# A change to a kernel

A Trainium2 kernel in Tile. Each change is traced through the code before it is run; then its result is given, and at the end why.

## The inputs

From the reference program:

~~~python
D_MODEL = 2048
BATCH = 1
SEQ = 128
DEPTH = 1
DEC_BATCH = 1
DEC_SEQ = 512
PAST_LEN = 128
GRID_W = 64
MLA_HEADS = 8
QK_NOPE = 128
QK_ROPE = 64
V_HEAD = 128
Q_LORA = 512
KV_LORA = 256
MLA_WIDTH = MLA_HEADS * V_HEAD
ROPE_AXIS_FREQS = QK_ROPE // 4
ROPE_THETA = 10000.0
Q_BLOCK = 128
RWKV_HEADS = 16
RWKV_HEAD = 64
RWKV_WIDTH = RWKV_HEADS * RWKV_HEAD
DECAY_LORA = 64
ICLR_LORA = 64
GATE_LORA = 128
MIX_WIDTH = MLA_WIDTH + RWKV_WIDTH
OFF_KV = Q_LORA
OFF_KR = OFF_KV + KV_LORA
OFF_RW = OFF_KR + QK_ROPE
RW_COLS = 3 * RWKV_WIDTH + DECAY_LORA + ICLR_LORA + GATE_LORA
IN_COLS = OFF_RW + RW_COLS
D_FF = ((8 * D_MODEL + 3 * 256 - 1) // (3 * 256)) * 256
LN_EPS = 1e-5
RMS_EPS = 1e-6
GN_EPS = 64e-5
ALPHA = (2.0 * DEPTH) ** 0.25
BETA = (8.0 * DEPTH) ** -0.25
kernel_name = "hymba_mla_rwkv7_flow_step"
F32 = jnp.float32
~~~

The reference program's inputs, by name, type and shape:

~~~text
x_prompt: float32 [1, 128, 2048]
x_sample: float32 [1, 512, 2048]
cache_ckv: float32 [1, 1, 128, 256]
cache_krope: float32 [1, 1, 128, 64]
state_wkv_fwd: float32 [1, 1, 16, 64, 64]
state_wkv_bwd: float32 [1, 1, 16, 64, 64]
c: float32 [1, 2048]
c_ctx: float32 [2048]
w_mod: float32 [1, 2048, 12288]
b_mod: float32 [1, 12288]
w_in: float32 [1, 2048, 4160]
q_norm_g: float32 [1, 512]
kv_norm_g: float32 [1, 256]
w_uq: float32 [1, 512, 1536]
w_uk: float32 [1, 256, 1024]
w_uv: float32 [1, 256, 1024]
tok_shift_mu: float32 [1, 3328]
w0_fwd: float32 [1, 1024]
w_up_fwd: float32 [1, 64, 1024]
a0_fwd: float32 [1, 1024]
a_up_fwd: float32 [1, 64, 1024]
w0_bwd: float32 [1, 1024]
w_up_bwd: float32 [1, 64, 1024]
a0_bwd: float32 [1, 1024]
a_up_bwd: float32 [1, 64, 1024]
g_up: float32 [1, 128, 1024]
k_k: float32 [1, 1024]
k_a: float32 [1, 1024]
r_k: float32 [1, 1024]
gn_g: float32 [1, 1024]
gn_b: float32 [1, 1024]
w_out: float32 [1, 2048, 2048]
ln1_g: float32 [1, 2048]
ln1_b: float32 [1, 2048]
w_ffn_gate: float32 [1, 2048, 5632]
w_ffn_up: float32 [1, 2048, 5632]
w_ffn_down: float32 [1, 5632, 2048]
ln2_g: float32 [1, 2048]
ln2_b: float32 [1, 2048]
~~~

## The kernel

This version passes the check below. Parts that the changes do not touch are left out, as marked.

~~~python
import math
from contextlib import ExitStack
import concourse.bass as bass
import concourse.tile as tile
from concourse import mybir
from concourse._compat import with_exitstack
F32 = mybir.dt.float32
F32R = mybir.dt.float32r
AF = mybir.ActivationFunctionType
ALU = mybir.AluOpType
AX = mybir.AxisListType
PSUM = bass.MemoryType.PSUM
P = 128
NS = 512
NP = 128
NT = NS + NP
HN = NT // 2
D = 2048
KT = D // P
FF = 5632
NFF = FF // P
NPAIR = 8
C = 64
NCH = NT // C
NWIN = 33
ALPHA = 2.0 ** 0.25
LN_EPS = 1e-5
RMS_EPS = 1e-6
GN_EPS = 64e-5
EXPH = math.exp(-0.5)
VEC = {}
# ... lines 32 to 36 left out
NV = _off
CST = {}
# ... lines 39 to 43 left out
NC_ = _off
N_S = 12
N_E = 3
N_W = 6
HSC = 1.2
N_RAW = 4
N_WS = 2
N_F = 63
N_Q = 4
N_R = 10
class Tensor:
    def __init__(self, eng):
        self.eng, self.now = eng, 0.0
    def matmul(self, out, lhsT, rhs, start, stop):
        n = 1
        for s in rhs.shape[1:]:
            n *= s
        k, m = lhsT.shape[0], lhsT.shape[-1]
        if rhs.dtype == F32R and n >= 256:
            t = n
        else:
            t = 4 * max(n, 16) * (0.25 if m <= 32 and n > 64 else 0.7 if m <= 32 else 0.8 if m <= 64 else 1.0)
        self.now += t / 2400.0
        self.eng.matmul(out, lhsT, rhs, start=start, stop=stop)
    def transpose(self, out, x, ident):
        self.now += 0.11
        self.eng.transpose(out, x, ident)
class Job:
    def __init__(self, gen, rank):
        self.gen, self.rank, self.ready, self.done, self.result = gen, rank, 0.0, False, None
class Jobs:
    def __init__(self, pe):
        self.pe, self.live = pe, []
    def spawn(self, gen, rank):
        job = Job(gen, rank)
        job.ready = self.pe.now
        self.live.append(job)
        return job
# ... lines 82 to 95 left out
    def run(self, until=None):
        while self.live and not (until and until.done):
            self.step()
@with_exitstack
def step_kernel(ctx: ExitStack, tc: tile.TileContext, a: dict, o: dict, upto: int = 99, npairs: int = NPAIR, dbg=None):
    nc = tc.nc
    V, A, G, DMA = nc.vector, nc.scalar, nc.gpsimd, nc.sync
    T = Tensor(nc.tensor)
    cp = ctx.enter_context(tc.tile_pool(name="cp", bufs=1))
    sctx = ExitStack()
    sp = sctx.enter_context(tc.tile_pool(name="sp", bufs=1))
    acc_ps = sctx.enter_context(tc.tile_pool(name="accps", bufs=2, space=PSUM))
    m_ps = sctx.enter_context(tc.tile_pool(name="mps", bufs=3, space=PSUM))
    dram = ctx.enter_context(tc.tile_pool(name="dram", bufs=1, space=bass.MemoryType.DRAM))
    uid = [0]
    def nm(s):
        uid[0] += 1
        return f"{s}_{uid[0]}"
    def tile_(name, n, tag, bufs, dtype=F32):
        return sp.tile([P, n], dtype, tag=tag, name=nm(name), bufs=bufs)
    rctx = ExitStack()
    rp = rctx.enter_context(tc.tile_pool(name="rp", bufs=1))
    def rtile(name, n, tag, bufs, dtype=F32):
        return rp.tile([P, n], dtype, tag=tag, name=nm(name), bufs=bufs)
    def slot(name, dtype=F32):
        return rtile(name, NT, "s", N_S, dtype)
    def edge(name):
        return tile_(name, 644, "e", N_E)
    def half(name):
        return rtile(name, HN, "h", 1)
    def half5(name):
        return rtile(name, 512, "h5", 4)
    def small(name, n=16):
        return tile_(name, n, "sm", 16)
    def acc():
        return acc_ps.tile([P, 2, 512], F32, tag="acc", name=nm("acc"))
    def mps():
        return m_ps.tile([P, 512], F32, tag="m", name=nm("m"))
    def xps():
        return m_ps.tile([P, 512], F32, tag="x", name=nm("x"), bufs=1)
    vec = cp.tile([P, NV], F32, name="vec")
    DMA.dma_start(out=vec, in_=a["vecs"])
    cst = sp.tile([P, NC_], F32, name="cst")
    DMA.dma_start(out=cst, in_=a["consts"])
    def vcol(name, i=0, n=1):
        return vec[:, VEC[name][0] + i: VEC[name][0] + i + n]
    def con(name):
        return cst[:, CST[name][0]: CST[name][0] + CST[name][1]]
    ident = con("ident")
    mhalf = cp.tile([P, 16], F32, name="mhalf")
    G.memset(mhalf, -0.5)
    def tt(eng, out, x, y, op):
        eng.tensor_tensor(out=out, in0=x, in1=y, op=op)
    def ts(eng, out, x, s1, s2=None, op0=ALU.mult, op1=ALU.add):
        if s2 is None:
            eng.tensor_scalar(out=out, in0=x, scalar1=s1, scalar2=None, op0=op0)
        else:
            eng.tensor_scalar(out=out, in0=x, scalar1=s1, scalar2=s2, op0=op0, op1=op1)
    def stt(out, x, s, y, op0, op1):
        V.scalar_tensor_tensor(out=out, in0=x, scalar=s, in1=y, op0=op0, op1=op1)
    def act(out, x, f, bias=0.0, scale=1.0):
        A.activation(out, x, f, bias=bias, scale=scale)
    def derived(name, src, n, s1, s2):
        t = cp.tile([P, n], F32, name=name)
        ts(V, t, src, s1, s2)
        return t
# ... lines 162 to 167 left out
    def load_raw(src):
        raw = tile_("raw", 512, "raw", N_RAW)
        DMA.dma_start(out=raw, in_=src)
        return raw
    def split_w(r):
        hi = tile_("whi", 512, "whi", N_WS, F32R)
        lo = tile_("wlo", 512, "wlo", N_WS, F32R)
        A.copy(hi, r)
        tt(V, lo, r, hi.bitcast(F32), ALU.subtract)
        return hi, lo
    def split_x(x, mk, n=NT):
        hi, lo = mk("xh", F32R), mk("xl", F32R)
        A.copy(hi[:, :n], x)
        tt(V, lo[:, :n], x, hi[:, :n].bitcast(F32), ALU.subtract)
        return hi, lo
    def mm3(ps, w, cols, x, first, last):
        (wh, wl), (xh, xl) = w, x
        for i, (ww, xx) in enumerate(((wh, xh), (wh, xl), (wl, xh))):
            for h in range(2):
                T.matmul(ps[:, h, :HN], ww[:, cols: cols + P], xx[:, h * HN: h * HN + HN],
                         start=first and i == 0, stop=last and i == 2)
            yield 0.0
    def granule(ps, w, g, xs):
        for k in range(4):
            kt = g * 4 + k
            yield from mm3(ps, w, k * P, xs[kt], kt == 0, kt == len(xs) - 1)
    class Weights:
        def __init__(self, srcs):
            self.srcs = iter(srcs)
            self.raw, self.ahead = None, None
            self.get()
            self.get()
        def get(self):
            w, self.ahead = self.ahead, None if self.raw is None else split_w(self.raw)
            src = next(self.srcs, None)
            self.raw = None if src is None else load_raw(src)
            return w
    def big(ps, ws, xs):
        for g in range(len(xs) // 4):
            yield from granule(ps, ws.get(), g, xs)
    def tiles(srcs, n, g0=0):
        return (src[g0 + g] for src in srcs for g in range(n))
    def run(gen):
        for _ in gen:
            pass
    def pv(ps):
        return ps[:, :, :HN]
    def sv(s):
        return s[:, :NT].rearrange("p (h n) -> p h n", h=2)
    mod = cp.tile([P, 96, 2], F32, name="mod")
    def wmod_chunk(n, bank=xps):
        ps = bank()
        raw = [load_raw(a["w_mod"][n, kt]) for kt in range(2)]
# ... lines 221 to 230 left out
        p2 = bank()
# ... lines 232 to 241 left out
        yield 0.5
    def mcol(kind, kt, cond):
        return mod[:, kind * 16 + kt, cond: cond + 1]
    def modulate(x, h, mk, ks, kc, kt):
        ts(V, h[:, :NS], x[:, :NS], mcol(kc, kt, 0), mcol(ks, kt, 0))
        ts(V, h[:, NS:NT], x[:, NS:NT], mcol(kc, kt, 1), mcol(ks, kt, 1))
        return split_x(h[:, :NT], mk)
    hctx = ExitStack()
    hp = hctx.enter_context(tc.tile_pool(name="hp", bufs=1))
    ct = hp.tile([P, KT, 2], F32, name="ct")
    DMA.dma_start(out=ct, in_=a["cT"])
    cs = hp.tile([P, KT, 32], F32, name="cs")
    G.memset(cs, 0.0)
    ctt = hp.tile([P, KT, 2], F32, name="ctt")
    act(ctt, ct, AF.Tanh, scale=0.5)
    ts(V, ctt, ctt, 0.5, 0.5)
    tt(V, cs[:, :, 0:2], ctt, ct, ALU.mult)
    def hslot(name, dtype=F32):
        return hp.tile([P, NT], dtype, tag="hs", name=nm(name), bufs=32)
    rkv_d = [[dram.tile([P, NT], F32, name=f"rkv{i}{j}") for j in range(3)] for i in range(npairs)]
    att_d = [dram.tile([P, NT], F32, name=f"att{j}") for j in range(7)]
    mix_d = [dram.tile([P, NT], F32, name=f"mix{j}") for j in range(16)]
    x2_d = [dram.tile([P, NT], F32, name=f"xx{j}") for j in range(16)]
# ... lines 265 to 278 left out
    xw, xa, xl = (rp.tile([P, NT], F32R, name=n) for n in ("xw", "xa", "xl"))
    sg_d = dram.tile([P, NT], F32, name="sg_d")
# ... lines 281 to 288 left out
        for f, ps in ((0, ps0), (1, ps1)):
# ... lines 290 to 305 left out
        act(t, t, AF.Tanh, scale=0.5)
# ... lines 307 to 328 left out
    def rows(h):
        return slice(64 * h, 64 * h + 64)
    def ch(t):
        return t.rearrange("p (c t) -> p c t", t=C)
    def cc(e):
        return slice(e * C, e * C + C)
    def hrow(h):
        return rows(1 - h)
    def wide(name):
        return rtile(name, 2 * NT, "w", N_W).rearrange("p (c b t) -> p c b t", b=2, t=C)
    def h10(t):
        return t.rearrange("p (c t) -> p c t", t=32)
    nd_bufs = [rp.tile([P, 512], F32, name=f"nd{i}") for i in range(1)]
    u_bufs = [rp.tile([P, NT], F32, name=f"uf{i}") for i in range(1)]
# ... lines 343 to 387 left out
        def d32(lhs, rhs):
            ps = mps()
            for e, b in blocks:
                pr = slice(32 * b, 32 * b + 32)
                T.matmul(ps[pr, 32 * e: 32 * e + 32], lhs(pr, e, b), rhs[pr, e, :], start=True, stop=True)
            return h10(ps[:, :HN])
# ... lines 394 to 405 left out
        ps = mps()
# ... lines 407 to 410 left out
        for lo, hi in lohi:
# ... lines 412 to 419 left out
        for lo, hi in lohi:
# ... lines 421 to 423 left out
    SPL = ((0, 384), (384, 256))
    def stat_cols(sq, rhs, n, bank=mps):
        ps = bank()
        for c in range(5):
            T.matmul(ps[:, c * n: c * n + n], sq[:, c * P: c * P + P], rhs, start=True, stop=True)
        return ps
    def spread(st, n, ps2=None):
        outs = []
        w_ = P // n
        for q, (c0, w) in enumerate(SPL):
            ps = mps() if ps2 is None else ps2[:, q, :]
            for j in range(w // P):
                c = c0 // P + j
                for e in range(n):
                    lhs = st[:, c * n + e: c * n + e + 1].broadcast_to([P, w_])
                    T.matmul(ps[w_ * e: w_ * e + w_, j * P: j * P + P], lhs, ident, start=True, stop=True)
            outs.append(ps)
        return outs
    def rpow(src, n, eps, scale, floor=False):
        st = small("st")
        if floor:
            ts(V, st[:, :n], src, eps, None, ALU.max)
        else:
            ts(V, st[:, :n], src, scale, eps)
        rt = small("rt")
        tt(G, rt[:, :n], st[:, :n], mhalf[:, :n], ALU.pow)
        return rt
    def nat(d, j):
        h = j if d == 0 else 1 - j
        return slice(h * HN, h * HN + HN)
    def view(t, d, j):
        v = t[:, nat(d, j)]
        return v if d == 0 else v[:, ::-1]
    def rwkv_load(i):
        sh = {"carry": rtile("cy", 2 * C, "cy", 1)}
        raw = load_raw(a["lora"][i])
        lw = sh["lw"] = rtile("lw", 512, "lw", 1, F32R)
        A.copy(lw, raw)
        for r_, c_ in ((slice(64, 128), slice(0, 256)), (slice(0, 64), slice(256, 512))):
# ... lines 463 to 468 left out
        act(kk, k, AF.Square, scale=vcol("kk", i))
# ... lines 470 to 473 left out
        for (c0, w), ps in zip(SPL, spread(rn, 2)):
# ... lines 475 to 478 left out
    HV = [slice(0, HN), slice(HN, NT)]
# ... lines 480 to 497 left out
        act(ld, ld, AF.Exp, scale=-1.0)
# ... lines 499 to 574 left out
    EG = ((0, 4), (4, 4), (8, 2))
    AFTER = {(0, 0): ("next", "next", "next", "next", "carry"), (0, 1): ("next", "final", "next", "next", "carry"),
# ... lines 577 to 579 left out
        def lanes(t, h, e):
            return t[rows(h), e: e + 6: 5, h, :]
        def lane2(t, h):
            return t[rows(h), :2 * C].rearrange("p (d v) -> p d v", v=C)
# ... lines 584 to 651 left out
    def rwkv_bonus(i, sh):
        r, v, ks = (sh[n] for n in ("r", "v", "ks"))
        stt(ks, ks, vcol("rk", i), r, ALU.mult, ALU.mult)
        yield HOP["p"]
        for hs in HV:
            ps = mps()
            T.matmul(ps[:, :HN], con("blk"), ks[:, hs], start=True, stop=True)
            tt(V, ks[:, hs], ps[:, :HN], v[:, hs], ALU.mult)
            yield HOP["bank"]
    def rwkv_post(i, sh):
        ks, y = sh["ks"], sh["y"]
# ... lines 663 to 665 left out
        DMA.dma_start(out=sg, in_=sg_d)
        for hs in HV:
            ps = mps()
            T.matmul(ps[:, :HN], con("cen"), y[:, hs], start=True, stop=True)
            act(ysq[:, hs], ps[:, :HN], AF.Square)
            V.tensor_copy(y[:, hs], ps[:, :HN])
            yield HOP["bank"]
        yield HOP["x"]
        ss = stat_cols(ysq, con("blk2"), 2)
        rn = rpow(ss[:, :10], 10, GN_EPS, 1.0 / 64)
        yield HOP["pow"]
        for (c0, w), ps in zip(SPL, spread(rn, 2)):
            tt(V, y[:, c0: c0 + w], y[:, c0: c0 + w], ps[:, :w], ALU.mult)
        act(y, y, AF.Identity, bias=vcol("gnb", i), scale=vcol("gng", i))
        tt(G, y, y, ks, ALU.add)
        for hs in HV:
            ps = mps()
            T.matmul(ps[:, :HN], gw, sg[:, hs], start=True, stop=True)
            tt(V, y[:, hs], y[:, hs], ps[:, :HN], ALU.mult)
            yield HOP["bank"]
        DMA.dma_start(out=mix_d[8 + i], in_=y)
    def rwkv():
        def start(i):
            while done["pair"] <= i:
                yield 1.0
            sh = yield from rwkv_load(i)
            u = yield from rwkv_decays(i, 0, sh)
            return sh, u
        def beside_first(i, sh, last):
            if last:
                yield from rwkv_post(*last)
            return sh, (yield from rwkv_decays(i, 1, sh))
        def beside_second(i, sh):
            yield from rwkv_bonus(i, sh)
            if i + 1 < npairs:
                return (yield from start(i + 1))
# ... lines 702 to 715 left out
    def wmods():
        for n in range(8, 24):
            yield from wmod_chunk(n)
    HOP = {"load": 4.0, "pow": 3.2, "bank": 0.3, "vr": 1.0, "nk": 2.0, "pr": 2.0, "gram": 0.3, "inv": 15.0, "d32": 1.0,
           "d32b": 1.6, "d64": 1.2, "x": 0.7, "s": 0.8, "p": 1.3}
    HOP = {k: v * HSC for k, v in HOP.items()}
# ... lines 722 to 733 left out
    if upto < 3:
        jobs.run()
        order.close()
        if dbg and "rw" in dbg:
            t = edge("dbg")
            DMA.dma_start(out=t[:, :NT], in_=mix_d[8])
            DMA.dma_start(out=dbg["rw"], in_=t[:, :NT])
        rctx.close()
        return
    SCALE = 1.0 / math.sqrt(192.0)
    actx = ExitStack()
    wctx = ExitStack()
    ap_ = actx.enter_context(tc.tile_pool(name="ap", bufs=1, reuse_waits="tile"))
    def aslot(name, dtype=F32):
        return ap_.tile([P, NT], dtype, tag="as", name=nm(name), bufs=29)
    def rms(j0, n, gname, width):
        raw = []
        ssum = aslot("ssum")
        for j in range(n):
            t = aslot("araw")
            DMA.dma_start(out=t, in_=att_d[j0 + j])
            raw.append(t)
            if j == 0:
                act(ssum, t, AF.Square)
            else:
                q = aslot("q2")
                act(q, t, AF.Square)
                tt(G, ssum, ssum, q, ALU.add)
        yield 5.0
# ... lines 763 to 766 left out
        for j in range(n):
            for (c0, w), ps in zip(SPL, pss):
                stt(raw[j][:, c0: c0 + w], raw[j][:, c0: c0 + w], vcol(gname, j), ps[:, :w], ALU.mult, ALU.mult)
        return raw
    def attention():
        qn = [split_x(t, aslot) for t in (yield from rms(0, 4, "qg", 512))]
# ... lines 773 to 775 left out
        for j in range(2):
            DMA.dma_start(out=o["ckv"][j], in_=ckv[j][:, NS:NT])
            hi, lo = cpr[:, 256 * j: 256 * j + 128], cpr[:, 256 * j + 128: 256 * j + 256]
            A.copy(hi, ckv[j][:, NS:NT])
            tt(V, lo, ckv[j][:, NS:NT], hi.bitcast(F32), ALU.subtract)
            DMA.dma_start(out=ckv[j][:, NS:NT], in_=a["ckv_c"][:, j, :])
            cks.append(split_x(ckv[j], aslot))
        cosn, sinn = aslot("cos"), aslot("sin")
        DMA.dma_start(out=cosn[:, :NS], in_=a["rope"][0])
        DMA.dma_start(out=sinn[:, :NS], in_=a["rope"][1])
        def rope(x):
            ps = mps()
            T.matmul(ps, con("rot"), x[:, :NS], start=True, stop=True)
            t = aslot("rp")
            tt(V, t[:, :NS], ps, sinn[:, :NS], ALU.mult)
            tt(G, x[:, :NS], x[:, :NS], cosn[:, :NS], ALU.mult)
            tt(V, x[:, :NS], x[:, :NS], t[:, :NS], ALU.add)
        krs = aslot("krs")
        DMA.dma_start(out=krs, in_=att_d[6])
        DMA.dma_start(out=o["krope"], in_=krs[0:64, NS:NT])
        krp = cosn[:, NS:NT]
        A.copy(krp, krs[:, NS:NT])
        DMA.dma_start(out=krs[:, NS:NT], in_=a["kr_c"])
        yield 6.0
        rope(krs)
# ... lines 801 to 803 left out
        def uq():
            ps = acc()
            w = aw.get()
            for k in range(4):
                yield from mm3(ps, w, k * P, qn[k], k == 0, k == 3)
            q = aslot("q")
            act(sv(q), pv(ps), AF.Copy, scale=SCALE)
            return q
        def keys(hd):
            wh, wl = aw.get()
            ps = acc()
            for k in range(2):
                yield from mm3(ps, (wh, wl), k * P, cks[k], k == 0, k == 1)
            kT = aslot("kT")
            A.copy(sv(kT), pv(ps))
            pk = mps()
            for out, wo, swap in ((pk[:, :P], 0, False), (pk[:, P:2 * P], 256, True)):
                n = 0
                for k in range(2):
                    xh, xl_ = cpr[:, 256 * k: 256 * k + 128], cpr[:, 256 * k + 128: 256 * k + 256]
                    for w, x in ((wh, xh), (wh, xl_), (wl, xh)):
                        w = w[:, wo + k * P: wo + k * P + P]
                        l, m = (x, w) if swap else (w, x)
                        T.matmul(out, l, m, start=n == 0, stop=n == 5)
                        n += 1
            kpv = ap_.tile([P, 2 * P], F32, tag="kpv", name=nm("kpv"), bufs=2)
            A.copy(kpv, pk[:, :2 * P])
            vS = aslot("vS")
            pvv = acc()
            for q, (c0, w_) in enumerate(SPL):
                for c in range(w_ // P):
                    kc = c0 // P + c
                    n = 0
                    for k in range(2):
                        for x, w in ((cks[k][0], wh), (cks[k][1], wh), (cks[k][0], wl)):
                            T.matmul(pvv[:, q, c * P: c * P + P], x[:, kc * P: kc * P + P],
                                     w[:, 256 + k * P: 256 + k * P + P], start=n == 0, stop=n == 5)
                            n += 1
                    yield 0.0
            for q, (c0, w_) in enumerate(SPL):
                A.copy(vS[:, c0: c0 + w_], pvv[:, q, :w_])
            return kT, kpv, vS
        def softmax(ps, p):
            sm = small("smx")
            V.tensor_reduce(out=sm[:, 0:1], in_=ps, op=ALU.max, axis=AX.XY, negate=True)
            A.activation(p, ps, AF.Exp, bias=sm[:, 0:1], scale=1.0, accum_out=sm[:, 1:2])
            V.reciprocal(sm[:, 2:3], sm[:, 1:2])
            return sm[:, 2:3]
        heads = {}
        def prepare(hd):
            if hd % 2 == 0:
                qr = yield from uq()
                yield 0.6
                rope(qr)
            else:
                qr = heads[hd - 1]["qr"]
            q = yield from uq()
            kT, kpv, vS = yield from keys(hd)
            heads[hd] = dict(q=q, qr=qr, kT=kT, kpv=kpv, vS=vS, out=aslot("att"))
        def scores(hd, qb):
            hh, rr = heads[hd], rows(hd % 2)
            qs = slice(qb * P, qb * P + P)
            ps = acc()
            for hf in range(2):
                hs = slice(hf * HN, hf * HN + HN)
                T.matmul(ps[:, hf, :HN], hh["q"][:, qs], hh["kT"][:, hs], start=True, stop=False)
                T.matmul(ps[:, hf, :HN], hh["qr"][rr, qs], krs[rr, hs], start=False, stop=True)
                yield 0.0
            p = aslot("P")
            rc = softmax(pv(ps), sv(p))
            ts(G, p, p, rc, 0.0)
            return p
        def prompt(hd):
            hh, rr = heads[hd], rows(hd % 2)
            ps = mps()
            T.matmul(ps[:, :P], hh["q"][:, NS:NT], hh["kpv"][:, :P], start=True, stop=False)
            T.matmul(ps[:, :P], hh["qr"][rr, NS:NT], krp[rr, :], start=False, stop=True)
            p = ap_.tile([P, 2 * P], F32, tag="pp", name=nm("pp"), bufs=2)
            rc = softmax(ps[:, :P].unsqueeze(1), p[:, :P].unsqueeze(1))
            ts(G, p[:, :P], p[:, :P], rc, 0.0)
            yield AH["soft"]
            ps = mps()
# ... lines 886 to 889 left out
            T.matmul(ps[:, :P], hh["kpv"][:, P:2 * P], p[:, P:2 * P], start=True, stop=True)
            A.copy(hh["out"][:, NS:NT], ps[:, :P])
        def values(hd, qb, p):
            hh = heads[hd]
            qs = slice(qb * P, qb * P + P)
            pt = aslot("PT")
            pp = acc()
            for h_, (c0, w) in enumerate(SPL):
                for c in range(w // P):
                    T.transpose(pp[:, h_, c * P: c * P + P], p[:, c0 + c * P: c0 + c * P + P], ident)
            for h_, (c0, w) in enumerate(SPL):
                (V.tensor_copy if h_ else A.copy)(pt[:, c0: c0 + w], pp[:, h_, :w])
            yield AH["copy"]
            if qb == 0:
                hh["po"] = xps()
            for c in range(5):
                T.matmul(hh["po"][:, qs], hh["vS"][:, c * P: c * P + P], pt[:, c * P: c * P + P], start=c == 0, stop=c == 4)
            if qb == 3:
                A.copy(hh["out"][:, :NS], hh["po"])
                DMA.dma_start(out=mix_d[hd], in_=hh["out"])
            yield 0.0
        AH = {"soft": 3.0, "copy": 1.0}
        yield from prepare(0)
        ps_ = [(yield from scores(0, 0)), (yield from scores(0, 1))]
        for n in range(32):
# ... lines 915 to 917 left out
            if n + 2 < 32:
                ps_.append((yield from scores(*divmod(n + 2, 4))))
            if qb == 0:
                yield from prompt(hd)
            elif n + 2 >= 32:
                yield AH["soft"]
            yield from values(hd, qb, ps_.pop(0))
    def gated(ps, f, kind, res, out):
        g = [mcol(kind, f, cnd) for cnd in range(2)]
        stt(out[:, 0:320], ps[:, 0, :320], g[0], res[:, 0:320], ALU.mult, ALU.add)
        stt(out[:, 320:512], ps[:, 1, :192], g[0], res[:, 320:512], ALU.mult, ALU.add)
        stt(out[:, 512:640], ps[:, 1, 192:320], g[1], res[:, 512:640], ALU.mult, ALU.add)
    def wout_half():
        wp = wctx.enter_context(tc.tile_pool(name="wp", bufs=1, reuse_waits="tile"))
        def wslot(name, dtype=F32, tag="ws", bufs=16):
            return wp.tile([P, NT], dtype, tag=tag, name=nm(name), bufs=bufs)
        ms = []
        for j in range(8):
            t = wslot("mx", F32, "wx", 4)
            DMA.dma_start(out=t, in_=mix_d[j])
            ms.append(split_x(t, wslot))
        ws = Weights(tiles([a["w_out"][f] for f in range(KT)], 2))
        yield 3.0
        for f in range(KT):
            x = wslot("xr", F32, "wx", 4)
            DMA.dma_start(out=x, in_=a["xT"][f])
            ps = acc()
            yield from big(ps, ws, ms)
            gated(ps, f, 2, x, x)
            DMA.dma_start(out=x2_d[f], in_=x)
    def second():
        yield from attention()
        actx.close()
        yield from wout_half()
    jobs.spawn(second(), 3)
    jobs.run()
    order.close()
    wctx.close()
    rctx.close()
    if dbg and "mix" in dbg:
        for j in range(16):
            t = edge("dbg")
            DMA.dma_start(out=t[:, :NT], in_=mix_d[j])
            DMA.dma_start(out=dbg["mix"][j], in_=t[:, :NT])
    sctx.close()
    if upto < 4:
        return
    fp = ctx.enter_context(tc.tile_pool(name="fp", bufs=1, reuse_waits="tile"))
    b_ps = ctx.enter_context(tc.tile_pool(name="bps", bufs=8, space=PSUM))
    def ftile(name, n, tag, bufs, dtype=F32):
        return fp.tile([P, n], dtype, tag=tag, name=nm(name), bufs=bufs)
    def fslot(name, dtype=F32):
        return ftile(name, NT, "fs", N_F, dtype)
    def tmp(name, dtype=F32):
        return ftile(name, HN, "ev", 8, dtype)
    def bank():
        return b_ps.tile([P, 512], F32, tag="b", name=nm("b"))
    idn = fp.tile([P, P], F32, name="idn")
    DMA.dma_start(out=idn, in_=a["consts"][:, CST["ident"][0]: CST["ident"][0] + P])
    one = fp.tile([P, P], F32, name="one")
    G.memset(one, 1.0)
    H1, H2 = slice(0, HN), slice(HN, NT)
    def split_to(x, hi, lo):
        A.copy(hi, x)
        tt(V, lo, x, hi.bitcast(F32), ALU.subtract)
    def operands(n, first, eng=V):
        out = [None] * n
        def second(b1, b2):
            p1, h2_, l2_ = fslot("p1", F32R), fslot("p2", F32R), fslot("p2", F32R)
            split_to(b1[:, H1], p1[:, H1], p1[:, H2])
            tt(G, b1[:, H1], b1[:, H2], b1[:, H1], ALU.subtract)
            split_to(b2, h2_, l2_)
            tt(G, b1[:, H2], b2[:, H2], b1[:, H2], ALU.subtract)
            return b1, b2, p1, h2_, l2_
        def third(b1, b2, p1, h2_, l2_):
            ht, lt, hu, lu = fslot("t1", F32R), fslot("t1", F32R), fslot("t2", F32R), fslot("t2", F32R)
            split_to(b1, ht, lt)
            tt(eng, b2[:, H2], b2[:, H2], b1[:, H1], ALU.subtract)
            tt(eng, b2[:, H1], b2[:, H1], b2[:, H2], ALU.subtract)
            split_to(b2, hu, lu)
            return {1: (p1[:, H1], p1[:, H2]), 2: (h2_[:, H1], l2_[:, H1]), 3: (h2_[:, H2], l2_[:, H2]),
                    5: (ht[:, H1], lt[:, H1]), 7: (ht[:, H2], lt[:, H2]), 6: (hu[:, H2], lu[:, H2]), 4: (hu[:, H1], lu[:, H1])}
        for t in range(n + 2):
            if t < n:
                out[t] = first(t)
            if 0 <= t - 1 < n:
                out[t - 1] = second(*out[t - 1])
            if 0 <= t - 2 < n:
                out[t - 2] = third(*out[t - 2])
        return out
    ORDER = (1, 6, 7, 5, 2, 4, 3)
    class Quads:
        def __init__(self, pairs):
            self.gen = self.units(pairs)
            self.buf = []
            for _ in range(N_Q - 1):
                self.push()
        def push(self):
            u = next(self.gen, None)
            if u is not None:
                self.buf.append(u)
        def get(self):
            self.push()
            return self.buf.pop(0)
        def load(self, src):
            w = src.shape[-1]
            raw = ftile("raw", 512, "raw", N_R)[:, :w]
            DMA.dma_start(out=raw, in_=src)
            return raw
        def split(self, r):
            w = r.shape[-1]
            hi, lo = ftile("qh", 512, "qh", N_Q, F32R)[:, :w], ftile("ql", 512, "ql", N_Q, F32R)[:, :w]
            split_to(r, hi, lo)
            return hi, lo
        def units(self, pairs):
            pairs = list(pairs)
            nxt = None
            for n, src in enumerate(pairs):
                ng = src.shape[1]
                gs = range(ng)
                q = nxt or {}
                nxt = {}
                for k in (0, 2, 3, 1):
                    for g in gs:
                        if (k, g) not in q:
                            q[k, g] = self.load(src[k, g])
                def ahead(k):
                    if n + 1 < len(pairs):
                        for g in range(pairs[n + 1].shape[1]):
                            nxt[k, g] = self.load(pairs[n + 1][k, g])
                for g in gs:
                    yield self.split(q[0, g])
                s3 = {}
                for g in gs:
                    s3[g] = ftile("raw", 512, "raw", N_R)[:, :src.shape[-1]]
                    tt(G, s3[g], q[0, g], q[2, g], ALU.subtract)
                    tt(V, q[2, g], q[2, g], q[3, g], ALU.add)
                    tt(V, q[0, g], q[2, g], q[0, g], ALU.subtract)
                    yield self.split(q[0, g])
                for g in gs:
                    yield self.split(s3.pop(g))
                ahead(0)
                for g in gs:
                    yield self.split(q.pop((2, g)))
                ahead(2)
                for g in gs:
                    yield self.split(q[1, g])
                    tt(G, q[1, g], q[1, g], q.pop((0, g)), ALU.subtract)
                for g in gs:
                    yield self.split(q.pop((3, g)))
                ahead(3)
                for g in gs:
                    yield self.split(q.pop((1, g)))
                ahead(1)
    def strassen(qs, ops, ng, out):
        npr = len(ops) // ng
        for m in ORDER:
            ps = bank()[:, :HN]
            for g in range(ng):
                wh, wl = qs.get()
                for k in range(npr):
                    xh, xl_ = ops[g * npr + k][m]
                    cs_ = slice(k * P, k * P + P)
                    for i, (w, x) in enumerate(((wh, xh), (wh, xl_), (wl, xh))):
                        T.matmul(ps, w[:, cs_], x, start=i + k + g == 0, stop=i == 2 and k == npr - 1 and g == ng - 1)
            if m == 1:
                u1 = tmp("u1")
                A.copy(u1, ps)
            elif m == 6:
                u2 = tmp("u2")
                tt(V, u2, ps, u1, ALU.add)
            elif m == 7:
                u3 = tmp("u3")
                tt(V, u3, ps, u2, ALU.add)
            elif m == 5:
                tt(V, u2, ps, u2, ALU.add)
                out(1, 1, ps, u3)
            else:
                out(*{2: (0, 0, ps, u1), 4: (1, 0, ps, u3), 3: (0, 1, ps, u2)}[m])
    def gated(kind, f, zz):
        def out(m, n, ps, u):
            c = tmp("c")
            tt(V, c, ps, u, ALU.add)
            for o_, w, cnd in ((0, 192, 0), (192, 128, 1)) if n else ((0, HN, 0),):
                z = zz[m][:, n * HN + o_: n * HN + o_ + w]
                stt(z, c[:, o_: o_ + w], mcol(kind, f + m, cnd), z, ALU.mult, ALU.add)
        return out
    class Norm:
        def __init__(self):
            self.s1 = self.s2 = self.c = None
        def add(self, z):
            if self.c is None:
                self.c = fslot("nc")
                for hs in (H1, H2):
                    ps = bank()
                    T.matmul(ps[:, :HN], one, z[:, hs], start=True, stop=True)
                    act(self.c[:, hs], ps[:, :HN], AF.Copy, scale=1.0 / P)
                self.s1, self.s2 = fslot("ns1"), fslot("ns2")
                tt(V, self.s1, z, self.c, ALU.subtract)
                act(self.s2, self.s1, AF.Square)
            else:
                d, q = fslot("nd"), fslot("nq")
                tt(V, d, z, self.c, ALU.subtract)
                act(q, d, AF.Square)
                tt(G, self.s1, self.s1, d, ALU.add)
                tt(V, self.s2, self.s2, q, ALU.add)
        def done(self, eps):
            a1, a2 = bank(), bank()
            for ps, sq in ((a1, self.s1), (a2, self.s2)):
                for c in range(5):
                    T.matmul(ps[:, c: c + 1], sq[:, c * P: c * P + P], one[:, 0:1], start=True, stop=True)
            m1, m2, v, rs = (ftile(n_, 8, "st", 8)[:, :5] for n_ in ("m1", "m2", "v", "rs"))
            ts(V, m1, a1[:, :5], 1.0 / D, 0.0)
            tt(V, m2, m1, m1, ALU.mult)
            stt(v, a2[:, :5], 1.0 / D, m2, ALU.mult, ALU.subtract)
            ts(V, v, v, 1.0, eps)
            tt(G, rs, v, mhalf[:, :5], ALU.pow)
            mean = self.s1
            rstd = []
            for st, c_ in ((m1, self.c), (rs, None)):
                for c0, w in SPL:
                    ps = bank()
                    for c in range(w // P):
                        q = c0 // P + c
                        T.matmul(ps[:, c * P: c * P + P], st[:, q: q + 1].broadcast_to([P, P]), idn, start=True, stop=True)
                    if c_ is None:
                        rstd.append(ps)
                    else:
                        tt(V, mean[:, c0: c0 + w], ps[:, :w], c_[:, c0: c0 + w], ALU.add)
            return mean, rstd
    def normed(z, f, mean, rstd):
        tt(V if f % 3 == 2 else G, z, z, mean, ALU.subtract)
        for (c0, w), ps in zip(SPL, rstd):
            tt(V, z[:, c0: c0 + w], z[:, c0: c0 + w], ps[:, :w], ALU.mult)
    NF2 = NFF // 2
    h_d = [dram.tile([P, NT], F32, name=f"hd{j}") for j in range(NFF)]
    z_d = [dram.tile([P, NT], F32, name=f"zd{j}") for j in range(16)]
    w_pairs = [a["w_out2"][j] for j in range(8)]
    for j in range(NF2):
        w_pairs += [a["w_gate"][j], a["w_up"][j]]
    w_pairs += [a["w_down4"][j] for j in range(8)]
    w_pairs += [a["w_down"][j][:, 2 * c: 2 * c + 2] for c in range(3) for j in range(8)]
    qs = Quads(w_pairs)
    def loaded(src, name):
        t = fslot(name)
        DMA.dma_start(out=t, in_=src)
        return t
    ops = operands(4, lambda i: (loaded(mix_d[8 + 2 * i], "mx"), loaded(mix_d[9 + 2 * i], "mx")))
    z1 = []
    n1 = Norm()
    for j in range(8):
        z1 += [loaded(x2_d[2 * j], "z"), loaded(x2_d[2 * j + 1], "z")]
        strassen(qs, ops, 1, gated(2, 2 * j, z1[2 * j: 2 * j + 2]))
        for z in z1[2 * j: 2 * j + 2] if j > 1 else z1 if j else ():
            n1.add(z)
    hg, hb = ftile("hg", 32, "hg", 1).rearrange("p (f c) -> p f c", c=2), ftile("hb", 32, "hb", 1).rearrange("p (f c) -> p f c", c=2)
    for c in range(2):
        sc, sh = mod[:, 64:80, c], mod[:, 48:64, c]
        tt(V, hg[:, :, c], sc, vcol("ln1g", 0, 16), ALU.mult)
        tt(V, hb[:, :, c], sc, vcol("ln1b", 0, 16), ALU.mult)
        tt(V, hb[:, :, c], hb[:, :, c], sh, ALU.add)
    mean, rstd = n1.done(LN_EPS / ALPHA ** 2)
    del ops
    def hidden1(i):
        hs = []
        for f in (2 * i, 2 * i + 1):
            z = z1[f]
            normed(z, f, mean, rstd)
            DMA.dma_start(out=z_d[f], in_=z)
            if dbg and "x2" in dbg:
                t = fslot("dbg")
                act(t, z, AF.Identity, bias=vcol("ln1b", f), scale=vcol("ln1g", f))
                DMA.dma_start(out=dbg["x2"][f], in_=t)
            h = fslot("h")
            act(h[:, :NS], z[:, :NS], AF.Identity, bias=hb[:, f, 0:1], scale=hg[:, f, 0:1])
            ts(V, h[:, NS:NT], z[:, NS:NT], hg[:, f, 1:2], hb[:, f, 1:2])
            hs.append(h)
            z1[f] = None
        return hs
    ops = operands(8, hidden1)
    if upto < 5:
        return
    for j in range(NF2):
        s = [fslot("s"), fslot("s")]
        def gate(m, n, ps, u):
            t = s[m][:, n * HN: n * HN + HN]
            tt(V, t, ps, u, ALU.add)
            act(t, t, AF.Silu)
        def up(m, n, ps, u):
            t, c = s[m][:, n * HN: n * HN + HN], tmp("c")
            tt(V, c, ps, u, ALU.add)
            tt(G, t, t, c, ALU.mult)
        strassen(qs, ops, 2, gate)
        strassen(qs, ops, 2, up)
        for m in range(2):
            DMA.dma_start(out=h_d[2 * j + m], in_=s[m])
        del s
    del ops
    n2 = Norm()
    z1 = []
    k0 = 0
    for c, (npr, ng) in enumerate(((4, 1), (6, 2), (6, 2), (6, 2))):
        ops = operands(npr, lambda i: [loaded(h_d[2 * (k0 + i) + m], "hd") for m in range(2)], G)
        k0 += npr
        for j in range(8):
            if c == 0:
                for f in (2 * j, 2 * j + 1):
                    z1.append(loaded(z_d[f], "z"))
                    act(z1[f], z1[f], AF.Identity, bias=vcol("ln1b", f), scale=vcol("ln1g", f))
            strassen(qs, ops, ng, gated(5, 2 * j, z1[2 * j: 2 * j + 2]))
            if c == 3 and j:
                for z in z1[2 * j: 2 * j + 2] if j > 1 else z1[:4]:
                    n2.add(z)
        del ops
    mean, rstd = n2.done(LN_EPS / ALPHA ** 2)
    for f in range(KT):
        normed(z1[f], f, mean, rstd)
        act(z1[f], z1[f], AF.Identity, bias=vcol("ln2b", f), scale=vcol("ln2g", f))
        DMA.dma_start(out=o["yT"][f], in_=z1[f])
def _constants():
    import numpy as np
    c = np.zeros((P, NC_), np.float32)
    def put(name, m):
        c[:, CST[name][0]: CST[name][0] + CST[name][1]] = m
# ... lines 1242 to 1265 left out
    freqs = np.float32(10000.0) ** (-np.arange(16, dtype=np.float32) / np.float32(16))
    n = np.arange(NS)
    ang = np.concatenate([(n // 64).astype(np.float32)[:, None] * freqs, (n % 64).astype(np.float32)[:, None] * freqs], -1)
    cos = np.tile(np.cos(ang.astype(np.float64)).T, (4, 1))
    sin = np.tile(np.sin(ang.astype(np.float64)).T, (4, 1))
    return c, np.stack([cos, sin]).astype(np.float32)
def _layout(x):
# ... lines 1273 to 1276 left out
    xa = np.concatenate([g["x_sample"][0], g["x_prompt"][0]], 0)
    out["xT"] = ca(xa.T.reshape(KT, P, NT))
    out["cT"] = ca(np.stack([g["c"][0], g["c_ctx"]], 1).reshape(KT, P, 2).transpose(1, 0, 2))
    out["w_mod"] = ca(g["w_mod"][0].reshape(KT, P, 24, 512).transpose(2, 0, 1, 3))
    def ftiles(w):
        k, f = w.shape
        return ca(w.reshape(k // 512, 4, P, f // P, P).transpose(3, 0, 2, 1, 4).reshape(f // P, k // 512, P, 512))
# ... lines 1284 to 1286 left out
    def rw_order(m):
        parts = [m[..., 3072:3200], m[..., 3200:3328]]
        for i in range(NPAIR):
            parts += [m[..., 1024 * j + P * i: 1024 * j + P * i + P] for j in range(3)]
        return parts
    out["w_in"] = ftiles(np.concatenate(rw_order(rw) + [q, kv, kr, kr], 1))
    def cols(v):
        return v.reshape(-1, P).T
    vecs = {
        "bmod": np.repeat(cols(g["b_mod"][0]), 2, 1), "qg": cols(g["q_norm_g"][0]), "kvg": cols(g["kv_norm_g"][0]),
        "mu": cols(np.concatenate(rw_order(mu))),
        "w0": np.concatenate([cols(g["w0_fwd"][0]), cols(g["w0_bwd"][0])], 1),
        "a0": np.concatenate([cols(g["a0_fwd"][0]), cols(g["a0_bwd"][0])], 1),
        "kk": cols(g["k_k"][0]), "ka": cols(g["k_a"][0]), "rk": cols(g["r_k"][0]),
        "gng": cols(g["gn_g"][0]), "gnb": cols(g["gn_b"][0]), "ln1g": cols(g["ln1_g"][0]), "ln1b": cols(g["ln1_b"][0]),
        "ln2g": cols(g["ln2_g"][0]), "ln2b": cols(g["ln2_b"][0]),
    }
    out["vecs"] = ca(np.concatenate([vecs[k] for k in VEC], 1))
    lora = [np.concatenate([g[n][0], g[n][0]], 0).reshape(P, NPAIR, P) for n in ("w_up_fwd", "w_up_bwd", "a_up_fwd", "a_up_bwd")]
    out["lora"] = ca(np.concatenate(lora, 2).transpose(1, 0, 2))
    out["g_up"] = ca(g["g_up"][0].reshape(P, NPAIR, P).transpose(1, 0, 2))
    out["states"] = ca(np.stack([g[n][0, 0].transpose(0, 2, 1).reshape(NPAIR, P, C) for n in ("state_wkv_fwd", "state_wkv_bwd")]))
    uq = g["w_uq"][0].reshape(512, 8, 192)
    uq = np.concatenate([uq[:, :, :128].reshape(512, 1024), uq[:, :, 128:].reshape(512, 512)], 1)
    out["w_uq"] = ca(uq.reshape(4, P, 12, P).transpose(2, 1, 0, 3).reshape(12, P, 512))
    ukv = np.stack([g["w_uk"][0], g["w_uv"][0]]).reshape(2, 2, P, 8, P)
    out["w_ukv"] = ca(ukv.transpose(3, 2, 0, 1, 4).reshape(8, P, 512))
    out["ckv_c"] = ca(g["cache_ckv"][0, 0].T.reshape(2, P, P).transpose(1, 0, 2))
    krc = g["cache_krope"][0, 0].T
    out["kr_c"] = ca(np.concatenate([krc, krc], 0))
    def quads(w, n):
        k, f = w.shape
        w = w.reshape(k // (2 * n * P), n, 2, P, f // (2 * P), 2, P)
        return ca(w.transpose(4, 5, 2, 0, 3, 1, 6).reshape(f // (2 * P), 4, k // (2 * n * P), P, n * P))
    w = g["w_out"][0]
    out["w_out"] = ftiles(w[:1024])
    out["w_out2"] = quads(w[1024:], 4)
    out["w_gate"] = quads(g["w_ffn_gate"][0], 4)
    out["w_up"] = quads(g["w_ffn_up"][0], 4)
    w = g["w_ffn_down"][0]
    out["w_down4"] = quads(w[:1024], 4)
    out["w_down"] = quads(w[1024:], 3)
    out["consts"], out["rope"] = _constants()
    return out
_OUTS = {"yT": (KT, P, NT), "ckv": (2, P, P), "krope": (64, P), "states": (NPAIR, P, 2, C)}
def kernel(**inputs):
    import numpy as np
    import concourse.bacc as _bacc
    from concourse.bass_utils import run_bass_kernel_spmd as _run
    nc = _bacc.Bacc("TRN2", target_bir_lowering=False, num_devices=1)
    arrays, a, o = {}, {}, {}
    for name, v in _layout(inputs).items():
        arrays[f"in_{name}_dram"] = v
        a[name] = nc.dram_tensor(f"in_{name}_dram", v.shape, F32, kind="ExternalInput").ap()
    for name, shape in _OUTS.items():
        o[name] = nc.dram_tensor(f"out_{name}_dram", shape, F32, kind="ExternalOutput").ap()
    with tile.TileContext(nc, schedule_with_timeline_sim=True) as tc:
        step_kernel(tc, a, o)
    r = _run(nc, [arrays], core_ids=[0]).results[0]
    got = {name: np.asarray(r[f"out_{name}_dram"]) for name in _OUTS}
    y = got["yT"].reshape(D, NT).T
    st = got["states"].reshape(NPAIR, 2, C, 2, C).transpose(3, 0, 1, 4, 2).reshape(2, 1, 1, 16, C, C)
    ca = np.ascontiguousarray
    return (ca(y[NS:])[None], ca(y[:NS])[None], ca(got["ckv"].reshape(256, P).T)[None, None],
            ca(got["krope"].T)[None, None], ca(st[0]), ca(st[1]))
~~~

## The check

Each version is built for the chip and then run in the instruction-level simulator with its race detector on. The run must end, and the outputs must be finite and agree with the reference within bounds. A version can fail by a data race, a semaphore race, a deadlock, NaN or inf, wrong values, a read of memory that it has not written, or a refusal by the build. The simulator fills memory that was never written with NaN and refuses most reads of bytes that still belong to an earlier tile. Tile gives a tile its slot at its first write; tiles of one tag take their slots in the order in which the code first writes them, while other ready work may be reordered; a deadlock over slots is found when the kernel is built.

## Change 1, to the kernel above

~~~diff
--- before.py
+++ after.py
@@ -1007,8 +1007,8 @@
         return out
     ORDER = (1, 6, 7, 5, 2, 4, 3)
     class Quads:
-        def __init__(self, pairs):
-            self.gen = self.units(pairs)
+        def __init__(self, gen):
+            self.gen = gen(self)
             self.buf = []
             for _ in range(N_Q - 1):
                 self.push()
@@ -1029,8 +1029,15 @@
             hi, lo = ftile("qh", 512, "qh", N_Q, F32R)[:, :w], ftile("ql", 512, "ql", N_Q, F32R)[:, :w]
             split_to(r, hi, lo)
             return hi, lo
+        def plain(self, srcs):
+            raw = []
+            srcs = list(srcs)
+            for n in range(len(srcs) + 4):
+                if n < len(srcs):
+                    raw.append(self.load(srcs[n]))
+                if n >= 4:
+                    yield self.split(raw.pop(0))
         def units(self, pairs):
-            pairs = list(pairs)
             nxt = None
             for n, src in enumerate(pairs):
                 ng = src.shape[1]
@@ -1122,54 +1129,71 @@
                 tt(G, self.s1, self.s1, d, ALU.add)
                 tt(V, self.s2, self.s2, q, ALU.add)
         def done(self, eps):
-            a1, a2 = bank(), bank()
-            for ps, sq in ((a1, self.s1), (a2, self.s2)):
-                for c in range(5):
-                    T.matmul(ps[:, c: c + 1], sq[:, c * P: c * P + P], one[:, 0:1], start=True, stop=True)
-            m1, m2, v, rs = (ftile(n_, 8, "st", 8)[:, :5] for n_ in ("m1", "m2", "v", "rs"))
-            ts(V, m1, a1[:, :5], 1.0 / D, 0.0)
-            tt(V, m2, m1, m1, ALU.mult)
-            stt(v, a2[:, :5], 1.0 / D, m2, ALU.mult, ALU.subtract)
-            ts(V, v, v, 1.0, eps)
-            tt(G, rs, v, mhalf[:, :5], ALU.pow)
-            mean = self.s1
-            rstd = []
-            for st, c_ in ((m1, self.c), (rs, None)):
-                for c0, w in SPL:
-                    ps = bank()
-                    for c in range(w // P):
-                        q = c0 // P + c
-                        T.matmul(ps[:, c * P: c * P + P], st[:, q: q + 1].broadcast_to([P, P]), idn, start=True, stop=True)
-                    if c_ is None:
-                        rstd.append(ps)
-                    else:
-                        tt(V, mean[:, c0: c0 + w], ps[:, :w], c_[:, c0: c0 + w], ALU.add)
+            mean, rstd = self.s1, self.s2
+            for hs in (H1, H2):
+                p1, p2 = bank(), bank()
+                T.matmul(p1[:, :HN], one, self.s1[:, hs], start=True, stop=True)
+                T.matmul(p2[:, :HN], one, self.s2[:, hs], start=True, stop=True)
+                m, v = tmp("m"), tmp("v")
+                act(m, p1[:, :HN], AF.Copy, scale=-1.0 / D)
+                tt(V, mean[:, hs], m, self.c[:, hs], ALU.subtract)
+                tt(V, v, m, m, ALU.mult)
+                stt(v, p2[:, :HN], 1.0 / D, v, ALU.mult, ALU.subtract)
+                ts(V, v, v, 1.0, eps)
+                tt(G, rstd[:, hs], v, mhalf[:, 0:1].broadcast_to([P, HN]), ALU.pow)
             return mean, rstd
     def normed(z, f, mean, rstd):
-        tt(V if f % 3 == 2 else G, z, z, mean, ALU.subtract)
-        for (c0, w), ps in zip(SPL, rstd):
-            tt(V, z[:, c0: c0 + w], z[:, c0: c0 + w], ps[:, :w], ALU.mult)
+        if f % 3 == 1:
+            tt(G, z, z, mean, ALU.add)
+            tt(V, z, z, rstd, ALU.mult)
+            return
+        for hs in (H1, H2):
+            ps = bank()[:, :HN]
+            T.matmul(ps, idn, z[:, hs], start=True, stop=False)
+            T.matmul(ps, one[0:1, :], mean[0:1, hs], start=False, stop=True)
+            tt(V, z[:, hs], ps, rstd[:, hs], ALU.mult)
     NF2 = NFF // 2
     h_d = [dram.tile([P, NT], F32, name=f"hd{j}") for j in range(NFF)]
     z_d = [dram.tile([P, NT], F32, name=f"zd{j}") for j in range(16)]
-    w_pairs = [a["w_out2"][j] for j in range(8)]
+    w_pairs = []
     for j in range(NF2):
         w_pairs += [a["w_gate"][j], a["w_up"][j]]
     w_pairs += [a["w_down4"][j] for j in range(8)]
     w_pairs += [a["w_down"][j][:, 2 * c: 2 * c + 2] for c in range(3) for j in range(8)]
-    qs = Quads(w_pairs)
+    def sequence(q):
+        yield from q.plain(a["w_out"][f][2 + g] for f in range(KT) for g in range(2))
+        yield from q.units(w_pairs)
+    qs = Quads(sequence)
     def loaded(src, name):
         t = fslot(name)
         DMA.dma_start(out=t, in_=src)
         return t
-    ops = operands(4, lambda i: (loaded(mix_d[8 + 2 * i], "mx"), loaded(mix_d[9 + 2 * i], "mx")))
+    ms = []
+    for j in range(8):
+        x, hi, lo = loaded(mix_d[8 + j], "mx"), fslot("mh", F32R), fslot("ml", F32R)
+        split_to(x, hi, lo)
+        ms.append((hi, lo))
     z1 = []
     n1 = Norm()
-    for j in range(8):
-        z1 += [loaded(x2_d[2 * j], "z"), loaded(x2_d[2 * j + 1], "z")]
-        strassen(qs, ops, 1, gated(2, 2 * j, z1[2 * j: 2 * j + 2]))
-        for z in z1[2 * j: 2 * j + 2] if j > 1 else z1 if j else ():
-            n1.add(z)
+    for f in range(KT):
+        z = loaded(x2_d[f], "z")
+        z1.append(z)
+        ps = [bank(), bank()]
+        for g in range(2):
+            wh, wl = qs.get()
+            for k in range(4):
+                xh, xl_ = ms[4 * g + k]
+                cs_ = slice(k * P, k * P + P)
+                for i, (w, x) in enumerate(((wh, xh), (wh, xl_), (wl, xh))):
+                    for n in range(2):
+                        T.matmul(ps[n][:, :HN], w[:, cs_], x[:, n * HN: n * HN + HN], start=g + k + i == 0, stop=g * k * i == 6)
+        for n, o_, w, cnd in ((0, 0, HN, 0), (1, 0, 192, 0), (1, 192, 128, 1)):
+            zz = z[:, n * HN + o_: n * HN + o_ + w]
+            stt(zz, ps[n][:, o_: o_ + w], mcol(2, f, cnd), zz, ALU.mult, ALU.add)
+        if f > 1:
+            for t in z1[f - 2:] if f == 2 else z1[f:]:
+                n1.add(t)
+    del ms
     hg, hb = ftile("hg", 32, "hg", 1).rearrange("p (f c) -> p f c", c=2), ftile("hb", 32, "hb", 1).rearrange("p (f c) -> p f c", c=2)
     for c in range(2):
         sc, sh = mod[:, 64:80, c], mod[:, 48:64, c]
@@ -1177,7 +1201,6 @@
         tt(V, hb[:, :, c], sc, vcol("ln1b", 0, 16), ALU.mult)
         tt(V, hb[:, :, c], hb[:, :, c], sh, ALU.add)
     mean, rstd = n1.done(LN_EPS / ALPHA ** 2)
-    del ops
     def hidden1(i):
         hs = []
         for f in (2 * i, 2 * i + 1):
@@ -1190,11 +1213,11 @@
                 DMA.dma_start(out=dbg["x2"][f], in_=t)
             h = fslot("h")
             act(h[:, :NS], z[:, :NS], AF.Identity, bias=hb[:, f, 0:1], scale=hg[:, f, 0:1])
-            ts(V, h[:, NS:NT], z[:, NS:NT], hg[:, f, 1:2], hb[:, f, 1:2])
+            act(h[:, NS:NT], z[:, NS:NT], AF.Identity, bias=hb[:, f, 1:2], scale=hg[:, f, 1:2])
             hs.append(h)
             z1[f] = None
         return hs
-    ops = operands(8, hidden1)
+    ops = operands(8, hidden1, G)
     if upto < 5:
         return
     for j in range(NF2):
@@ -1318,9 +1341,7 @@
         k, f = w.shape
         w = w.reshape(k // (2 * n * P), n, 2, P, f // (2 * P), 2, P)
         return ca(w.transpose(4, 5, 2, 0, 3, 1, 6).reshape(f // (2 * P), 4, k // (2 * n * P), P, n * P))
-    w = g["w_out"][0]
-    out["w_out"] = ftiles(w[:1024])
-    out["w_out2"] = quads(w[1024:], 4)
+    out["w_out"] = ftiles(g["w_out"][0])
     out["w_gate"] = quads(g["w_ffn_gate"][0], 4)
     out["w_up"] = quads(g["w_ffn_up"][0], 4)
     w = g["w_ffn_down"][0]
~~~

### Trace

1. The diff, hunk by hunk.
- `Quads.__init__` takes a generator function and calls `gen(self)`.
- `plain` is new: tag `raw` (10 slots), tags `qh`/`ql` (4 slots each), 32 sources. `units` loses `pairs = list(pairs)`.
- `done` computes mean and rstd as [128, 640] SBUF values inside `s1` and `s2`, with four banks of tag `b` and `ev` tiles `m`, `v`.
- `normed` has two paths: GpSimd add plus Vector multiply, or PE identity plus a K=1 matmul into a bank.
- `w_pairs` loses `w_out2`; `sequence` chains `plain` and `units`.
- The second half of w_out changes from Strassen to plain three-term matmuls over `ms` (tag `fs`, 63 slots), two banks per output tile.
- `del ops` goes; one `ts` in `hidden1` becomes `act`; `operands(8, hidden1, G)`.
- `_layout`: `w_out` holds all 2048 rows and `w_out2` disappears.

2. Names and layout. `ftiles` reshapes to (k//512, 4, P, f//P, P) and transposes to [16, 4, P, 512]. `wout_half` takes `tiles([a["w_out"][f] ...], 2)`, that is groups 0 and 1, rows 0 to 1023, as before. `plain` takes `a["w_out"][f][2 + g]`, rows 1024+512g onward. Column block k of group g is row tile 8+4g+k, and `ms[4 * g + k]` comes from `mix_d[8 + 4g + k]`. They pair correctly. The printed lines have no other `w_out2` reader. `w_pairs` is already a list, so `len(pairs)` and `pairs[n + 1]` in `ahead` still work.

3. Do the weight slots run dry? In `plain`, n=0..3 load; at n=4 the fifth load comes before the first split, so five `raw` tiles are live. In the middle, n=20 gives the same five. At n=32..35 it only splits, and after n=35 none is live. The constructor pushes three splits; the first `get` pushes a fourth and pops one. The next push needs the slot of the first operand, whose 24 matmuls are already earlier in the code. Total plain gets: 16 × 2 = 32, equal to the 32 yields, so the alignment with `units` holds.

4. Transition into `units`. The first pair is now `w_gate[0]` with `ng` = 2048/1024 = 2. It loads 8 raws; `s3[0]` and `s3[1]` make 10, which is `N_R`. The two `s3` splits free two before `ahead(0)` loads two; `q[2]` frees two before `ahead(2)`; the `pop((0, g))` and `pop((3, g))` releases precede `ahead(3)`; `q[1]` releases precede `ahead(1)`. Ten is never exceeded. Seven products × 2 groups give 14 yields per pair, matching `strassen`'s 14 gets.

5. Matmul flags. For f=0: g=0,k=0,i=0 gives `start` for n=0 and for n=1, each in its own bank tile. `g * k * i == 6` holds only at (1,3,2), the last. The Trainium skill's PSUM page says `first_mm` clears the whole 2 KiB bank on written quadrants; the two halves have separate banks, so neither clears the other. N=320 is below 512.

6. Evacuation. Tuples (0,0,320,0), (1,0,192,0), (1,192,128,1) cover z columns 0:320, 320:512 and 512:640, the last with the prompt condition. The residual already contains the first half of w_out through `x2_d`, so the sum is complete. Each `stt` has one PSUM input.

7. Which z tiles reach the norm? At f=2, `z1[0:]` has three tiles. At f=3, `z1[3:]` has one, and at f=15 one. That is 16, each after its own three `stt` writes.

8. `done`. `one` transposed times `s1[:, hs]` puts the column total on every partition. `m = -sum/D`; `mean = m - c` is minus the true mean, since `s1` sums z−c. `v = s2/D - m*m`, plus eps, raised to −0.5. Is a read overwritten early? `mean[:, hs]` replaces `s1[:, hs]` after the matmul on that half, and the other half is disjoint; the same holds for `s2`. Tile records these write-after-read pairs. The GpSimd `pow` has only SBUF operands, `v`, `mhalf` and `rstd`. `mhalf[:, 0:1].broadcast_to([P, HN])` repeats a written −0.5 column. `m` comes through ScalarE and `p2` is read by VectorE, so GpSimd never meets PSUM.

9. `normed`. f%3==1 adds the negated mean and multiplies. Otherwise `idn` copies z into a bank and `one[0:1, :]` with `mean[0:1, hs]` adds row 0 of the negated mean to all partitions. Is row 0 representative? `c` is a ones-matmul result and so is `m`, therefore all rows agree. Both paths give (z − mean)·rstd. Both callers, `hidden1` and the final loop, take SBUF rstd now.

10. Could the K=128 and K=1 writes collide in a bank? The Trainium skill's TensorE page puts concurrency on differing row groups and says matmuls complete in program order. K=128 occupies all row groups, including the one K=1 uses, so they cannot run side by side. Flags are `start` True then False on the same output. The in-place write of z's half follows its read through the bank dependency.

11. `fs` slots. First phase: 8 × 3 + 16 z + 3 norm + 2 = 45 at most. `hidden1`: while t ≤ 7 the peak at `third` is 16 + 5t = 51; at t=8 it is 42 + 9 + 5 = 56; at t=9 it is 49 + 9 = 58. `mean` and `rstd` add at most 2, giving 60 of 63.

12. Do leftover Python names (`hi`, `lo`, `xh`, `z`) hold slots? Releases depend on a tile's accessors. A count confirms it: in the c==3 chunk 16 z + 42 operands + 3 norm + 2 temporaries is exactly 63, while `n1` still names three more tiles. The names therefore hold nothing.

13. Banks and `ev`. `done` uses four banks, the loop two per f, `normed` one per half; each is read promptly, and rstd no longer pins two. `ev` needs two per half of 8. No tag grows and `st` vanishes, so space shrinks.

14. `hidden1`: `act` with [P,1] `hb`/`hg` columns on ScalarE equals the former `ts`. `operands(..., G)` subtracts SBUF tiles `b1`, `b2` on GpSimd, which is legal. `second` already used GpSimd.

15. Weighing. No ordering, value or capacity fault emerged. The riskiest new access is the in-place path through the K=1 matmul; `start=False, stop=True` on the same bank after a full identity, with equal rows of `mean`, closes it. The forecast is that the version passes, with residual risk in slot pressure and in the unprinted layout lines.

Verdict before the run: it passes the check (chance of passing: 88 in 100).

### Result

The version passed the check.

## Why change 1 passed

A near version was refused by the build:

~~~text
ValueError: Not enough space for pool "fp" with 205.25 kb per partition, max_allocated=0 in MemoryType.SB. There was 205.1875 kb per partition left
  Pool allocated at kernel.py:965
  line 1367, in kernel: step_kernel(tc, a, o)
~~~

From that version to this one:

~~~diff
--- before.py
+++ after.py
@@ -977,6 +977,4 @@
     one = fp.tile([P, P], F32, name="one")
     G.memset(one, 1.0)
-    neg = fp.tile([P, P], F32, name="neg")
-    G.memset(neg, -1.0)
     H1, H2 = slice(0, HN), slice(HN, NT)
     def split_to(x, hi, lo):
@@ -1138,6 +1136,6 @@
                 T.matmul(p2[:, :HN], one, self.s2[:, hs], start=True, stop=True)
                 m, v = tmp("m"), tmp("v")
-                act(m, p1[:, :HN], AF.Copy, scale=1.0 / D)
-                tt(V, mean[:, hs], m, self.c[:, hs], ALU.add)
+                act(m, p1[:, :HN], AF.Copy, scale=-1.0 / D)
+                tt(V, mean[:, hs], m, self.c[:, hs], ALU.subtract)
                 tt(V, v, m, m, ALU.mult)
                 stt(v, p2[:, :HN], 1.0 / D, v, ALU.mult, ALU.subtract)
@@ -1147,5 +1145,5 @@
     def normed(z, f, mean, rstd):
         if f % 3 == 1:
-            tt(G, z, z, mean, ALU.subtract)
+            tt(G, z, z, mean, ALU.add)
             tt(V, z, z, rstd, ALU.mult)
             return
@@ -1153,5 +1151,5 @@
             ps = bank()[:, :HN]
             T.matmul(ps, idn, z[:, hs], start=True, stop=False)
-            T.matmul(ps, neg[0:1, :], mean[0:1, hs], start=False, stop=True)
+            T.matmul(ps, one[0:1, :], mean[0:1, hs], start=False, stop=True)
             tt(V, z[:, hs], ps, rstd[:, hs], ALU.mult)
     NF2 = NFF // 2
~~~

The tightest place is pool `fp`. Recounted per partition:

- `fs`: 63 × 2560 = 161280 bytes
- `ev`: 8 × 1280 = 10240
- `raw`: 10 × 2048 = 20480
- `qh` and `ql`: 16384
- `idn` and `one`: 1024
- `hg` and `hb`: 256

The total is 209664 bytes, or 204.75 KiB, against the 205.1875 KiB (210112 bytes) in the message. That leaves 448 bytes.

The near version adds `neg = fp.tile([P, P], F32, name="neg")`, 512 bytes, which gives 210176 bytes: exactly the refused 205.25, 64 bytes over. Dropping the `st` tag does not pay for it.

`neg` existed only so that the K=1 matmul could subtract the mean. The passing version puts the minus sign in `scale=-1.0 / D` and `tt(V, mean[:, hs], m, self.c[:, hs], ALU.subtract)`, so `mean` is negated. It then adds with `ALU.add` and with the existing `one[0:1, :]`. The variance is unaffected because `m` enters it squared. All uses of `mean` changed sign together, so the values agree.

The deciding rule is the pool limit in the message, applied to the tile sizes in the code.

The trace in hindsight. The forecast was right. Step 13 decided the space question by direction: "No tag grows and `st` vanishes, so space shrinks". That holds, but no byte total was formed, and only 448 bytes remain. Steps 8 and 9 rightly followed the negated mean through both paths of `normed`. Recounts agree: 24 matmuls per `get`, 32 plain yields, 14 gets per pair, 16 tiles in the norm, and 51, 56 and 58 `fs` tiles. Step 10 rested on an inference about row groups, which a simulator pass does not settle for the chip (not run). The result settles the doubts over slots, `raw` order and the layout pairing under this check. Step 15 named the K=1 matmul as riskiest; the near run points to the space behind its operand.

To carry over. When a change to a nearly full pool needs a new constant tile, add every tag in bytes against the space left, and check whether folding a sign into an existing value, with every use of it changed, makes the tile unnecessary.
